# A change to a kernel

A Trainium2 kernel in raw Bass. Each change is traced through the code before it is run; then its result is given, and at the end why.

## The inputs

From the reference program:

~~~python
D_MODEL = 1024
BATCH = 1
SEQ = 1024
DEPTH = 2
DEC_BATCH = 8
DEC_SEQ = 8
PAST_LEN = 8192
PAGE_SIZE = 128
N_MIXERS = 2
N_ATT_LAYERS = (DEPTH + 1) // 2
N_DN_LAYERS = DEPTH // 2
EPS = 1e-6
N_HEADS = 8
HEAD_DIM = D_MODEL // N_HEADS
N_KV_HEADS = 2
GROUP = N_HEADS // N_KV_HEADS
ATT_WIDTH = N_HEADS * HEAD_DIM
IDX_HEADS = 8
IDX_DIM = 64
TOPK_MAX = 256
Q_BLOCK = 128
ATT_SIZES = (ATT_WIDTH, N_KV_HEADS * HEAD_DIM, N_KV_HEADS * HEAD_DIM, IDX_HEADS * IDX_DIM, IDX_DIM, IDX_HEADS, ATT_WIDTH)
ATT_IN = 2 * ATT_WIDTH + 2 * N_KV_HEADS * HEAD_DIM + IDX_HEADS * IDX_DIM + IDX_DIM + IDX_HEADS
DN_HEADS = 8
DN_DK = 128
DN_DV = 128
DN_WIDTH = DN_HEADS * DN_DV
CONV_W = 4
CONV_DIM = 2 * DN_HEADS * DN_DK + DN_WIDTH
CHUNK = 64
DN_IN = CONV_DIM + DN_WIDTH + 2 * DN_HEADS
kernel_name = 'dsa_gated_deltanet_hybrid_step'
_drawn_inputs = setup_inputs
def setup_inputs(seed: int = 0) -> dict:
    key = jax.random.key(seed)
    ks = jax.random.split(key, 24)
    n_pages = PAST_LEN // PAGE_SIZE
    n_pool = (5 * DEC_BATCH * n_pages) // 4
    def nrm(k, shape, scale=1.0):
        return scale * jax.random.normal(k, shape, jnp.float32)
    page_table = jax.random.permutation(ks[7], n_pool)[: DEC_BATCH * n_pages].reshape(DEC_BATCH, n_pages).astype(jnp.int32)
    dt = jnp.exp(jax.random.uniform(ks[20], (N_DN_LAYERS, DN_HEADS), jnp.float32, np.log(1e-3), np.log(1e-1)))
    return {
        'x_prompt': nrm(ks[0], (BATCH, SEQ, D_MODEL)),
        'x_sample': nrm(ks[1], (DEC_BATCH, DEC_SEQ, D_MODEL)),
        'cache_k': nrm(ks[2], (n_pool, PAGE_SIZE, N_ATT_LAYERS, N_KV_HEADS, HEAD_DIM)),
        'cache_v': nrm(ks[3], (n_pool, PAGE_SIZE, N_ATT_LAYERS, N_KV_HEADS, HEAD_DIM)),
        'cache_idx_k': nrm(ks[4], (n_pool, PAGE_SIZE, N_ATT_LAYERS, IDX_DIM)),
        'state_dn_S': nrm(ks[5], (DEC_BATCH, N_DN_LAYERS, DN_HEADS, DN_DK, DN_DV), 0.1),
        'state_dn_conv': nrm(ks[6], (DEC_BATCH, N_DN_LAYERS, CONV_W - 1, CONV_DIM)),
        'page_table': page_table,
        'att_norm': 1.0 + nrm(ks[8], (N_ATT_LAYERS, D_MODEL), 0.05),
        'att_w_in': nrm(ks[9], (N_ATT_LAYERS, D_MODEL, ATT_IN), D_MODEL ** -0.5),
        'att_q_gain': 1.0 + nrm(ks[10], (N_ATT_LAYERS, HEAD_DIM), 0.05),
        'att_k_gain': 1.0 + nrm(ks[11], (N_ATT_LAYERS, HEAD_DIM), 0.05),
        'att_ik_gain': 1.0 + nrm(ks[12], (N_ATT_LAYERS, IDX_DIM), 0.05),
        'att_w_out': nrm(ks[13], (N_ATT_LAYERS, ATT_WIDTH, D_MODEL), ATT_WIDTH ** -0.5),
        'dn_norm': 1.0 + nrm(ks[14], (N_DN_LAYERS, D_MODEL), 0.05),
        'dn_w_in': nrm(ks[15], (N_DN_LAYERS, D_MODEL, DN_IN), D_MODEL ** -0.5),
        'dn_conv_w': nrm(ks[16], (N_DN_LAYERS, CONV_W, CONV_DIM), CONV_W ** -0.5),
        'dn_A_log': jnp.log(jax.random.uniform(ks[17], (N_DN_LAYERS, DN_HEADS), jnp.float32, 1.0, 16.0)),
        'dn_dt_bias': dt + jnp.log(-jnp.expm1(-dt)),
        'dn_o_gain': 1.0 + nrm(ks[18], (N_DN_LAYERS, DN_DV), 0.05),
        'dn_w_out': nrm(ks[19], (N_DN_LAYERS, DN_WIDTH, D_MODEL), DN_WIDTH ** -0.5),
    }
def setup_inputs(seed=0):
    import zlib
    import numpy as np
    out = dict(_drawn_inputs(seed))
    spreads = {}
    factors = {'att_q_gain': 8.0}
    for name, (base, spread) in spreads.items():
        noise = np.random.default_rng([zlib.crc32(name.encode()), seed]).standard_normal(out[name].shape)
        drawn = base * np.exp(spread * noise) if base else spread * noise
        out[name] = __import__('jax').numpy.asarray(drawn.astype(out[name].dtype))
    for name, factor in factors.items():
        out[name] = (out[name] * factor).astype(out[name].dtype)
    return out
~~~

## The kernel

This version passes the check below. Parts that the changes do not touch are left out, as marked.

~~~python
from contextlib import ExitStack
import numpy as np
import concourse.bass as bass
from concourse import mybir
F32 = mybir.dt.float32
I32 = mybir.dt.int32
U32 = mybir.dt.uint32
ALU = mybir.AluOpType
ACT = mybir.ActivationFunctionType
AX = mybir.AxisListType
P = 128
DM = 1024
KT = DM // P
SEQ = 1024
NT = SEQ // P + 1
ROWS = NT * P
DB, DS = 8, 8
NS = DB * DS
PAST = 8192
PAGE = 128
NPG = PAST // PAGE
POOLN = 640
H, G, HD = 8, 2, 128
GRP = H // G
IH, ID = 8, 64
TOPK = 256
EPS = 1e-6
NB = SEQ // P
FREE = TOPK // P
KM = [P * i * (i + 1) // 2 for i in range(NB + 1)]
CONV = 3072
CW_TAPS = 4
BIG = 1e30
# ... lines 34 to 42 stand in the diff
WR = 3
KEYS, RPG = 16, 8
SEQ_ORDER = (0, 1, 4, 5, 2, 3, 6, 7)
NGI = PAST // (KEYS * P)
# ... lines 47 to 60 left out
def chain(eng, sem):
    n = [0]
    def link(ins):
        n[0] += 1
        ins.then_inc(sem, 1)
        eng.wait_ge(sem, n[0])
    return link
# ... lines 68 to 70 left out
    return [(h, a, cw) for h in range(IH) for a in range(0, w, cw)]
def prompt_topk(keep, junk, dve, link):
# ... lines 73 to 103 stand in the diff
        link(dve.scalar_tensor_tensor(same, upto, room[:, s:s + 1], same, ALU.is_le, ALU.mult))
# ... lines 105 to 116 stand in the diff
    NTRIO = NT // 3
    XR = 3
    NEW = DS // 2
    with ExitStack() as ctx:
        def sb(name, shape, dt=F32):
            return ctx.enter_context(nc.sbuf_tensor(name, shape, dt))
        def sem(name):
            return new_sem(nc, env, "ix_" + name)
# ... lines 125 to 129 left out
        junk = sb("junk_x", [P, DM])
# ... lines 131 to 136 left out
        topj = sb("junk_topk", [P, 2 * 4 * P])
# ... lines 138 to 144 left out
        mhalf = sb("mhalf", [P, 1])
        pti = sb("pt_int", [16, DB * NGI], I32)
        ptf = sb("pt_f", [16, DB * NGI])
# ... lines 148 to 156 left out
        ident, xnT, ikT, iw_nat, key_mask = (keep[k] for k in ("ident", "xnT", "ikT", "iw_nat", "key_mask"))
# ... lines 158 to 173 left out
        parts = [(i,) + q for i in range(FREE, NB) for q in parts_of(i)]
# ... lines 175 to 177 left out
        block = ctx.enter_context(nc.Block())
# ... lines 179 to 220 left out
        def _(pool):
# ... lines 222 to 225 left out
            def rms_x(n):
# ... lines 227 to 231 left out
                pool.tensor_tensor(rsx[:, par, :], msx[:, par, :], mhalf[:], ALU.pow).then_inc(rsx_ok, 1)
            def rms_ik(n):
# ... lines 234 to 238 left out
                pool.tensor_tensor(rsi[rows(n), par, :], msi[rows(n), par, :], mhalf[rows(n), :], ALU.pow).then_inc(rsi_ok, 1)
# ... lines 240 to 317 left out
        def _(act):
            def square_x(n):
# ... lines 320 to 325 left out
                act.activation(junk[:], x[:, n % XR, :], ACT.Square, accum_out=ssx[:, par, :]).then_inc(ssx_ok, 1)
# ... lines 327 to 332 left out
            def take_keys(n):
# ... lines 334 to 343 left out
                act.activation(junk_i[rows(n), :], ikr[rows(n), n % 2, :], ACT.Square, accum_out=ssi[rows(n), n % 2, :]).then_inc(ssi_ok, 1)
# ... lines 345 to 380 left out
        def _(dve):
            link = chain(dve, dch)
            toplink = env["topk_chain"]["link"] = chain(dve, env["topk_chain"]["sem"])
            topk = prompt_topk(keep, topj, dve, toplink)
# ... lines 385 to 414 left out
            dve.tensor_copy(ptf[:], pti[:]).then_inc(ptf_ok, 1)
# ... lines 416 to 460 left out
def sample_scores(nc, env):
    d, keep = env["dram"], env["keep"]
# ... lines 463 to 466 left out
    with ExitStack() as ctx:
        def sb(name, shape, dt=F32):
            return ctx.enter_context(nc.sbuf_tensor(name, shape, dt))
        def sem(name):
            return new_sem(nc, env, name)
        cmn = sb("new_causal", [P, NEW])
        kTs = sb("kTs", [P, 4, CW])
        rl = sb("relu_s", [P, RB, 2, CW])
        junk = sb("junk_topk_s", [P, 2 * 8 * P])
        tps = ctx.enter_context(nc.psum_tensor("tps", [P, 2, 4, P], F32))
        sps = ctx.enter_context(nc.psum_tensor("sps", [P, 2, 2, CW], F32))
        rps = ctx.enter_context(nc.psum_tensor("rps", [P, 2, CW], F32))
        ident, scores, bd, wred, ikn, kraw = (keep[k] for k in ("ident", "scores", "iq_blockdiag", "iw_reduce", "ik_new", "kraw"))
# ... lines 480 to 499 left out
        block = ctx.enter_context(nc.Block())
# ... lines 501 to 599 left out
def head_project(nc, env, between):
    d, keep = env["dram"], env["keep"]
    m, NC, ACC = NT, 5, 6
    QK = (H + G) * HD
    with ExitStack() as ctx:
        def sb(name, shape, dt=F32):
            return ctx.enter_context(nc.sbuf_tensor(name, shape, dt))
        def sem(name):
            return new_sem(nc, env, "hp_" + name)
# ... lines 609 to 612 left out
        gqc = sb("gq_col", [P, 1])
        raw = sb("raw", [P, 2, QK])
        sq = sb("sq", [P, (H + G) // 2, HD])
        sgate = sb("sgate", [P, 2, DM])
        qTb = sb("qTb", [P, H, P])
        junk = sb("junk_topk_h", [P, 2 * 8 * P])
        ssh = sb("ssh", [P, 2, H + G])
        msh = sb("msh", [P, 2, H + G])
        rsh = sb("rsh", [P, 2, H + G])
        mhalf = sb("mhalf_h", [P, H + G])
        tpb = ctx.enter_context(nc.psum_tensor("tpb", [P, 2, 4, P], F32))
# ... lines 624 to 649 left out
        block = ctx.enter_context(nc.Block())
        @block.gpsimd
        def _(pool):
            link = chain(pool, pool_chain)
            link(pool.memset(mhalf[:], -0.5))
            def rms_heads(n):
# ... lines 656 to 662 left out
                pool.tensor_tensor(rsh[q, par, :], msh[q, par, :], mhalf[q, :], ALU.pow).then_inc(rsh_ok, 1)
                if n >= 1:
                    pool.wait_ge(rsh_ok, n + 1)
                    pool.tensor_scalar(keep["q_scale"][:, n - 1, :], rsh[:, par, 0:H], -1.0, None, ALU.mult).then_inc(qsc_ok, 1)
# ... lines 667 to 670 left out
        def _(sp):
# ... lines 672 to 674 left out
            def store(n):
# ... lines 676 to 679 left out
                sp.dma_start(d["k_all"][out, :], raw[q, par, DM:QK]).then_inc(st[par], 16)
# ... lines 681 to 687 left out
            def first_block():
# ... lines 689 to 692 left out
                sp.dma_start(blk["gate"][:, 0, :], d["gate_d"][row, :]).then_inc(first_gate, 16)
# ... lines 694 to 760 left out
        def _(act):
# ... lines 762 to 850 left out
                        squares(n)
            for u in range(3):
# ... lines 853 to 864 stand in the diff
                for h in range(0 if n == 0 else H, H + G):
                    r = raw[q, par, h * HD:(h + 1) * HD]
                    ins = dve.scalar_tensor_tensor(r, r, rsh[q, par, h:h + 1], (gqs if h < H else gk)[q, :], ALU.mult, ALU.mult)
                ins.then_inc(nat_ok, 1)
            def gate(n, c):
                q = rows(n)
                v = sgate[q, n % 2, (c - 3) * 512:(c - 2) * 512]
                dve.wait_ge(tanh_ok, gate_at[n, c])
                dve.scalar_tensor_tensor(v, v, 1.0, acc[q, at[n, c] % ACC, :], ALU.add, ALU.mult).then_inc(acc_rd, 1)
            def gate_samples():
                v = sgate[:, 0, 0:512]
                dve.wait_ge(tanh_ok, gate_at[0, 2])
                dve.scalar_tensor_tensor(v, v, 1.0, acc[:, at[0, 2] % ACC, :], ALU.add, ALU.mult).then_inc(acc_rd, 1)
# ... lines 878 to 895 stand in the diff
                gate(n, 3)
                gate(n, 4)
def selection_homes(home):
    rows, at = {}, 4224
    for name, parts, width, dt in (("idxf", P, TOPK, F32), ("pg2", P, TOPK, F32), ("phys2", P, 2 * TOPK, F32), ("pti", P, NPG // 2, I32), ("ptf", P, NPG // 2, F32),
                                   ("off", P, 1, F32), ("rv", NS, TOPK, F32), ("ri", NS, TOPK, F32), ("take", NS, TOPK, F32), ("key", NS, TOPK, F32),
                                   ("keyi", NS, TOPK, I32), ("pgi", NS, TOPK, I32), ("ofi", NS, TOPK, I32), ("pg", NS, TOPK, F32), ("of", NS, TOPK, F32), ("phys", NS, TOPK, F32)):
# ... lines 903 to 906 left out
def extraction(env, sem):
    keep = env["keep"]
    scores, top_v, top_i = keep["scores"], keep["top_v"], keep["top_i"]
    state = {}
    def run(dve, first, last):
        link = state.setdefault("link", chain(dve, sem))
# ... lines 913 to 922 left out
def prompt_attend(nc, env, between):
    d, keep = env["dram"], env["keep"]
    ident, kT, v_nat, key_mask, wo = (keep[k] for k in ("ident", "kT", "v_nat", "key_mask", "wo"))
    NH = NB * H
    LR = 3
    OG_AT, Y_AT, RES_AT = 3, 4, 5
    SQUARE_AT, NORM_AT = 3, 6
    with ExitStack() as ctx:
        def sb(name, shape, dt=F32):
            return ctx.enter_context(nc.sbuf_tensor(name, shape, dt))
        def sem(name):
            return new_sem(nc, env, name)
        q, gate, x, og = (keep["first_blk"][k] for k in ("q", "gate", "x", "og"))
        lm = sb("lm", [P, LR, SEQ])
        nmx = sb("nmx_blk", [P, H])
        rs = sb("rs_blk", [P, H])
        ri = sb("ri_blk", [P, H])
# ... lines 940 to 944 left out
        nxt, ss, rss = keep["dn_ahead"], keep["dn_ss"], keep["dn_rs"]
        mhalf = sb("mhalf_pa", [P, 1])
        x1_in, ss_ok, rs_ok, xn_ok = [env["stores"]["dx_in0"], env["stores"]["dx_in1"]], *(env["stores"][k] for k in ("dss_ok", "drs_ok", "dxn_ok"))
        gx_in = sem("gx_in")
        half_ok = sem("half_pa")
        once = env["stores"]["pa_once"]
        q_in, g_in, xb_in = ([s, sem(t)] for s, t in zip(env["first_blk"], ("q_in1", "g_in1", "xb_in1")))
# ... lines 952 to 954 left out
        exp_ok = sem("p_ok")
        tp_done = sem("tpb_done")
# ... lines 957 to 963 stand in the diff
        turns = []
        for s in range(NH + 1):
            i, h = divmod(s, H)
            if s + 2 < NH:
                uses.append(("l", s + 2))
            if (h == OG_AT and 1 <= i) or s == NH:
                turns.append(("og", i - 1 if s < NH else NB - 1))
# ... lines 971 to 982 left out
            return tp_at[t] + (2 if t[0] == "og" else (tiles(t[1]) + 3) // 4)
        block = ctx.enter_context(nc.Block())
        @block.sync
        def _(sp):
# ... lines 987 to 990 left out
            def load_gate(i):
                sp.dma_start(gate[:, i % 2, :], d["gate_d"][rows(i), :]).then_inc(g_in[i % 2], 16)
# ... lines 993 to 998 left out
            for i in range(NB):
# ... lines 1000 to 1006 stand in the diff
                if i + 2 < NB:
                    sp.wait_ge(y_out[i % 2], 16 * (i // 2 + 1))
                    load_x(i + 2)
                if i < 2:
                    sp.dma_start(nxt[:, i, :], d["y1_d"][rows(i), :]).then_inc(x1_in[i], 16)
                if i == NORM_AT - 2:
                    sp.wait_ge(ss_ok, 2)
                    sp.dma_start(nxt[:, 2, :], d["dn_norm"][0:1, :].partition_broadcast(P)).then_inc(gx_in, 16)
                    sp.dma_start(keep["w_z0"][:], d["dn_w_in"].rearrange("l (k p) n -> p (l k) n", p=P)[:, :, CONV:CONV + 512]).then_inc(env["stores"]["wz_in0"], 16)
            for u in range(2):
# ... lines 1017 to 1029 stand in the diff
                n = at[u]
                if n >= 2:
# ... lines 1032 to 1034 left out
            def logits(hc):
                i, h = divmod(hc, H)
# ... lines 1037 to 1051 left out
            def turn_probs(hc):
                pe.wait_ge(exp_ok, hc + 1)
                turn(("p", hc), lm[:, hc % LR, :], tiles(hc))
            def weigh(hc):
                g = hc % H // GRP
                pe.wait_ge(tp_evac, turned(("p", hc)))
                if hc >= 2:
                    pe.wait_ge(o_taken, hc - 1)
                for k in range(tiles(hc)):
                    ins = pe.matmul(ops[:, hc % 2, 0:HD], pT[:, hc % 2, k, :], v_nat[:, k + 1, g * HD:(g + 1) * HD],
# ... lines 1062 to 1068 stand in the diff
                pe.wait_ge(tp_evac, turned(("og", i)))
                if i == 0:
                    pe.wait_ge(once, 16)
                for a in range(0, DM, 512):
# ... lines 1073 to 1092 left out
        def _(act):
            def exps(hc):
                h, w = hc % H, tiles(hc) * P
                act.wait_ge(lm_ok, hc + 1)
                act.activation(lm[:, hc % LR, 0:w], lm[:, hc % LR, 0:w], ACT.Exp, bias=nmx[:, h:h + 1], scale=-1.0,
                               accum_out=rs[:, h:h + 1]).then_inc(exp_ok, 1)
# ... lines 1099 to 1109 left out
            def take_out(hc):
                i, h = divmod(hc, H)
                act.wait_ge(o_done, hc + 1)
                if i >= 2 and h == 0:
                    act.wait_ge(tp_done, turned(("og", i - 2)))
                act.copy(og[:, i % 2, h * HD:(h + 1) * HD], ops[:, hc % 2, 0:HD]).then_inc(o_taken, 1)
            exps(0)
            for hc in range(NH):
# ... lines 1118 to 1120 left out
                if i == SQUARE_AT and h in (6, 7):
# ... lines 1122 to 1125 left out
                    act.activation(nxt[:, 2, :], nxt[:, t, :], ACT.Square, accum_out=ss[:, t, :]).then_inc(ss_ok, 1)
# ... lines 1127 to 1135 left out
        def _(dve):
            link = chain(dve, dv)
            def masked(hc):
                i, h = divmod(hc, H)
# ... lines 1140 to 1142 left out
                    dve.wait_ge(tp_done, turned(("p", hc - LR)))
                if hc >= H:
# ... lines 1145 to 1159 stand in the diff
                dve.wait_ge(ring_done, at["y", i] + 1)
# ... lines 1161 to 1167 stand in the diff
            for hc in range(NH):
                i, h = divmod(hc, H)
                if hc + 2 < NH:
# ... lines 1171 to 1178 stand in the diff
                    dve.wait_ge(gx_in, 16)
                    dve.scalar_tensor_tensor(nxt[:, t, :], nxt[:, t, :], rss[:, t, :], nxt[:, 2, :], ALU.mult, ALU.mult).then_inc(xn_ok, 1)
                between(dve, NX_P + int((NX_B - NX_P) * ahead / total + 0.5), NX_P + int((NX_B - NX_P) * (ahead + span(hc)) / total + 0.5))
# ... lines 1182 to 1188 left out
        for n, (key, reader) in enumerate(uses):
# ... lines 1190 to 1201 left out
def dn_inputs(nc, env, between):
    d, keep = env["dram"], env["keep"]
# ... lines 1204 to 1206 left out
    with ExitStack() as ctx:
        def sb(name, shape, dt=F32):
            return ctx.enter_context(nc.sbuf_tensor(name, shape, dt))
        def sem(name):
            return new_sem(nc, env, name)
# ... lines 1212 to 1214 left out
        junk = sb("junk_dn", [P, DM])
# ... lines 1216 to 1219 left out
        ss, rs = keep["dn_ss"], keep["dn_rs"]
        mhalf = sb("mhalf_dn", [P, 1])
# ... lines 1222 to 1232 left out
        pch = sem("pool_chain_dn")
        w_in, cw_in = env["w_ch_in"], env["cw_in"]
        sel, sel_in, top_v, top_i = keep["sel"], env["sel_in"], keep["top_v"], keep["top_i"]
        block = ctx.enter_context(nc.Block())
        @block.sync
        def _(sp):
# ... lines 1239 to 1252 left out
            for n in range(NB):
                if n == 2:
                    sp.dma_start(sel["off"], d["c_parity"]).then_inc(sel_in, 16)
                    for b in range(DB):
                        for u in range(2):
                            sp.dma_start(sel["pti"][u * NS + b * DS:u * NS + (b + 1) * DS, :],
                                         d["page_table"][b:b + 1, u * NPG // 2:(u + 1) * NPG // 2].partition_broadcast(DS)).then_inc(sel_in, 16)
# ... lines 1260 to 1271 left out
        def _(pool):
            link = chain(pool, pch)
            link(pool.memset(mhalf[:], -0.5))
            def rms(n):
                pool.wait_ge(ss_ok, n + 1)
                link(pool.tensor_scalar(ss[:, n % 2, :], ss[:, n % 2, :], 1.0 / DM, EPS, ALU.mult, ALU.add))
                pool.tensor_tensor(rs[:, n % 2, :], ss[:, n % 2, :], mhalf[:], ALU.pow).then_inc(rs_ok, 1)
# ... lines 1279 to 1281 left out
            for n in range(NB):
# ... lines 1283 to 1287 left out
                pool.tensor_tensor(gz[:, n % 2, :].rearrange("p (h e) -> p h e", h=H), th[:, n % 2, :].rearrange("p (h e) -> p h e", h=H),
                                   go[:].unsqueeze(1).broadcast_to([P, H, HD]), ALU.mult).then_inc(gz_ok, 1)
# ... lines 1290 to 1320 left out
        def _(act):
            def square(n):
# ... lines 1323 to 1327 left out
                act.activation(junk[:], x[n % XR], ACT.Square, accum_out=ss[:, n % 2, :]).then_inc(ss_ok, 1)
# ... lines 1329 to 1346 left out
        def _(dve):
            link = chain(dve, env["sel_chain"])
            def merged():
                dve.wait_ge(sel_in, 16 * (1 + 2 * DB))
                link(dve.tensor_copy(sel["idxf"], top_i[:]))
                link(dve.tensor_scalar(sel["idxf"], sel["idxf"], 2.0, sel["off"], ALU.mult, ALU.add))
                link(dve.tensor_copy(sel["rv"], top_v[NS:P, ::-1]))
                link(dve.tensor_copy(sel["ri"], sel["idxf"][NS:P, ::-1]))
                link(dve.tensor_tensor(sel["take"], sel["idxf"][0:NS, :], sel["ri"], ALU.is_lt))
                link(dve.tensor_tensor(sel["key"], top_v[0:NS, :], sel["rv"], ALU.is_equal))
                link(dve.tensor_tensor(sel["take"], sel["take"], sel["key"], ALU.mult))
                link(dve.tensor_tensor(sel["key"], top_v[0:NS, :], sel["rv"], ALU.is_gt))
                link(dve.tensor_tensor(sel["take"], sel["take"], sel["key"], ALU.max))
                link(dve.tensor_tensor(sel["key"], sel["idxf"][0:NS, :], sel["ri"], ALU.subtract))
                link(dve.tensor_tensor(sel["key"], sel["key"], sel["take"], ALU.mult))
                link(dve.tensor_tensor(sel["key"], sel["key"], sel["ri"], ALU.add))
                link(dve.tensor_copy(sel["keyi"], sel["key"]))
                link(dve.tensor_scalar(sel["pgi"], sel["keyi"], 7, None, ALU.arith_shift_right))
                link(dve.tensor_scalar(sel["ofi"], sel["keyi"], 127, None, ALU.bitwise_and))
                link(dve.tensor_copy(sel["pg"], sel["pgi"]))
                dve.tensor_copy(sel["of"], sel["ofi"])
                dve.tensor_copy(sel["ptf"], sel["pti"])
                dve.tensor_copy(sel["pg2"][0:NS, :], sel["pg"])
                link(dve.tensor_scalar(sel["pg2"][NS:, :], sel["pg"], float(-NPG // 2), None, ALU.add))
# ... lines 1371 to 1386 stand in the diff
    top_v, top_i = keep["top_v"], keep["top_i"]
    w, cw_n, ba, al, dtb = (keep[k] for k in ("w_ch", "conv_w_nat", "ba", "a_log", "dt_bias"))
    beta, g_dec = keep["beta"][:, 1:, :], keep["g"][:, 1:, :]
    NCH = CONV // P
# ... lines 1391 to 1395 left out
    QUADS = NS // STRIPS
    DIAG = 32 + H
# ... lines 1398 to 1406 stand in the diff
        return t * QT + STRIPS * (i % STRIPS) + i // STRIPS
    weight = [1 + (QT + AHEAD <= j < NS) for j in range(NU)]
    def point(j):
        return FIRST + (LAST - FIRST) * sum(weight[:j]) // sum(weight)
# ... lines 1411 to 1413 left out
    with ExitStack() as ctx:
        def sb(name, shape, dt=F32):
            return ctx.enter_context(nc.sbuf_tensor(name, shape, dt))
        def sem(name):
            return new_sem(nc, env, name)
        t1 = sb("t1_g", [P, NB, H])
        t2 = sb("t2_g", [P, NB, H])
        xp = sb("x_pad", [P, 2, 3 + SEQ])
        tail = sb("tail", [P, 3, NCH])
        nb = sb("new_buf", [3 * NCH, P])
# ... lines 1424 to 1432 stand in the diff
        hit = keep["scores"][0:NS, 0:DS * TOPK].rearrange("p (s k) -> p s k", k=TOPK)
# ... lines 1434 to 1436 left out
        mask_s = sb("mask_s", [P, 4, TOPK])
# ... lines 1438 to 1455 left out
        rs = sb("rs", [P, 1])
# ... lines 1457 to 1465 left out
        cw_t, cw_ok, zero_ok, x_ok, tail_ok, tail_t, nb_ok, conv_ok, th_ok, silu_ok = (
            sem("ch_" + s) for s in ("cw_t", "cw_ok", "zero_ok", "x_ok", "tail_ok", "tail_t", "nb_ok", "conv_ok", "th_ok", "silu_ok"))
# ... lines 1468 to 1470 left out
        mk_in, phys_ok, row_t, row_ok, mask_done, mask_ok = (sem("sel_" + s) for s in ("mk_in", "phys_ok", "row_t", "row_ok", "mask_done", "mask_ok"))
# ... lines 1472 to 1476 left out
        block = ctx.enter_context(nc.Block())
# ... lines 1478 to 1480 left out
        def _(sp):
# ... lines 1482 to 1516 left out
            for s in st:
# ... lines 1518 to 1524 stand in the diff
                if j >= KR:
# ... lines 1526 to 1544 left out
        def _(pe):
# ... lines 1546 to 1552 left out
            def row_turns():
                pe.wait_ge(phys_ok, 1)
# ... lines 1555 to 1557 left out
            def mask(t):
# ... lines 1559 to 1561 left out
                pe.matmul(lgt[:, TOPK:TOPK + 32], eq[:, t, :], selb[:].rearrange("p a b -> p (a b)"), start=True, stop=True).then_inc(mask_done, 1)
# ... lines 1563 to 1591 left out
            def turn_probs(t):
# ... lines 1593 to 1599 left out
                pe.transpose(lgt[0:32, 256:256 + P], pr[:, TOPK:TOPK + 32], ident[:]).then_inc(pt_done, 1)
# ... lines 1601 to 1666 left out
        def _(act):
            def take_half(c, s):
                act.wait_ge(mm, 2 * c + s + 1)
                if s == 0:
                    act.wait_ge(zero_ok, 1)
                    if c >= 2:
                        act.wait_ge(conv_ok, c - 1)
                act.copy(xp[:, c % 2, 3 + s * 512:3 + (s + 1) * 512], acc[:, s, :]).then_inc(x_ok, 1)
                if s == 1:
                    act.wait_ge(x_ok, 2 * c + 2)
                    act.copy(tail[:, :, c], xp[:, c % 2, SEQ:]).then_inc(tail_ok, 1)
            def gate(c):
                act.wait_ge(conv_ok, c + 1)
                if c >= 1:
                    act.wait_ge(silu_ok, c)
                act.activation(th[:], y[:, c % YR, :], ACT.Tanh).then_inc(th_ok, 1)
# ... lines 1683 to 1696 left out
            def unit(j):
# ... lines 1698 to 1701 left out
                for t in range(NQT):
                    b = QT * (t + 1)
                    if j == b:
# ... lines 1705 to 1707 left out
                        act.activation(pr[:], lg[:], ACT.Exp, bias=mx[:], accum_out=rs[:]).then_inc(ex_ok, 1)
# ... lines 1709 to 1728 left out
        def _(dve):
# ... lines 1730 to 1746 left out
                ins.then_inc(conv_ok, 1)
            def gated_conv(c):
# ... lines 1749 to 1762 stand in the diff
                link(dve.tensor_tensor(phys, phys, phys2[0:NS, 0, :], ALU.add))
                dve.scalar_tensor_tensor(phys, phys, float(PAGE), of, ALU.mult, ALU.add).then_inc(phys_ok, 1)
# ... lines 1765 to 1775 left out
            def masks():
                dve.wait_ge(mk_in, 32)
                for t in range(NQT):
                    dve.wait_ge(mask_done, t + 1)
                    dve.tensor_copy(mask_s[:, t, :], lgt[:, 0:TOPK])
                    dve.tensor_tensor(mask_n[:, t, :], lgt[:, TOPK:TOPK + 32], cmn[:], ALU.add).then_inc(mask_ok, 1)
# ... lines 1782 to 1806 left out
            def normed(t):
                dve.wait_ge(ex_ok, t + 1)
                link(dve.reciprocal(rs[:], rs[:]))
                dve.tensor_scalar(pr[:], pr[:], rs[:], None, ALU.mult).then_inc(pr_ok, 1)
# ... lines 1811 to 1818 left out
            def gated(t):
                dve.wait_ge(ot_done, t + 1)
                for g in range(G):
                    hh = slice(g * GRP, (g + 1) * GRP)
                    ins = dve.tensor_tensor(og[:, hh, t * QT:(t + 1) * QT], op[:, t % 2, (2 + g) * HD:(3 + g) * HD].rearrange("p (q h) -> p h q", h=H)[:, hh, :],
                                            gT[:, hh, t * QT:(t + 1) * QT], ALU.mult)
                ins.then_inc(o_ok, 1)
# ... lines 1826 to 1839 left out
            def step_sizes():
                link(dve.tensor_tensor(t1[:], ba[:, :, H:], dtb[:].unsqueeze(1).broadcast_to([P, NB, H]), ALU.add))
                dve.scalar_tensor_tensor(t2[:], t1[:], -1.0, t1[:], ALU.mult, ALU.max).then_inc(gb, 1)
            def decays():
                dve.wait_ge(ga, 1)
                link(dve.tensor_scalar(beta, beta, 1.0, None, ALU.add))
                link(dve.reciprocal(beta, beta))
# ... lines 1847 to 1854 stand in the diff
                if c >= 1:
                    gated_conv(c - 1)
# ... lines 1857 to 1875 left out
def dn_sample(nc, env):
    d, keep = env["dram"], env["keep"]
    ident, cw = keep["ident"], keep["conv_w"]
    NCH = CONV // P
    SEG = CW_TAPS - 1 + DS
# ... lines 1881 to 1884 left out
    with ExitStack() as ctx:
        def sb(name, shape, dt=F32):
            return ctx.enter_context(nc.sbuf_tensor(name, shape, dt))
        def sem(name):
            return new_sem(nc, env, "sm_" + name)
# ... lines 1890 to 1900 left out
        ss = sb("ss_s", [NS, 1])
        rs = sb("rs_s", [P, 1])
        mhalf = sb("mhalf_s", [NS, 1])
# ... lines 1904 to 1908 left out
        xp = sb("x_pad_s", [P, NCH, DB, SEG])
# ... lines 1910 to 1914 left out
        junk = th[0:NS, :]
# ... lines 1916 to 1929 left out
        ga, gb, ach, dch, pch = (sem(s) for s in ("ga", "gb", "act_chain", "dve_chain", "pool_chain"))
        nb_out, front_in, q1_in, gy1_in, ss_in = (env["stores"][k] for k in ("nbs_out", "front_in", "q1_in", "gy1_in", "ss_in"))
        block = ctx.enter_context(nc.Block())
        wv = d["dn_w_in"].rearrange("l (k p) n -> p (l k) n", p=P)
        @block.sync
        def _(sp):
# ... lines 1936 to 1944 left out
            sp.dma_start(w_ba[:], wv[:, :, CONV + DM:CONV + DM + 16]).then_inc(wb_in, 16)
            for u in range(3, NR):
                load(u)
            sp.dma_start(wz[:], wv[:, :, CONV:CONV + DM]).then_inc(wz_in, 16)
# ... lines 1949 to 1965 left out
        def _(pool):
# ... lines 1967 to 1974 left out
            pool.tensor_tensor(rs[0:NS, :], ss[:], mhalf[:], ALU.pow).then_inc(rs_ok, 1)
            pool.wait_ge(rs_ok, 2)
            pool.tensor_scalar(rsh[:], rs[:], 0.5, None, ALU.mult).then_inc(rs_ok, 1)
# ... lines 1978 to 1986 left out
            for c in range(2):
                v = th[0:NS, c * 512:(c + 1) * 512].rearrange("p (h e) -> p h e", h=H // 2)
                pool.wait_ge(z_rd, c + 1)
                pool.tensor_tensor(v, v, go[:].unsqueeze(1).broadcast_to([NS, H // 2, HD]), ALU.mult).then_inc(gz_ok, 1)
# ... lines 1991 to 2083 left out
        def _(dve):
# ... lines 2085 to 2109 left out
            def gated(n):
                cs = slice(n * CG, (n + 1) * CG)
                dve.wait_ge(tanh_ok, n + 1)
                dve.scalar_tensor_tensor(y[:, cs, :], thc[:, cs, :], 1.0, y[:, cs, :], ALU.add, ALU.mult).then_inc(silu_ok, 1)
# ... lines 2114 to 2133 left out
def dn_scan(nc, env):
    d, keep = env["dram"], env["keep"]
# ... lines 2136 to 2138 left out
    with ExitStack() as ctx:
        def sb(name, shape, dt=F32):
            return ctx.enter_context(nc.sbuf_tensor(name, shape, dt))
        def sem(name):
            return new_sem(nc, env, "sc_" + name)
        wo = keep["home"][:].rearrange("p (h n) -> p h n", h=H)
        S = sb("S_p", [P, H, HD])
# ... lines 2146 to 2178 left out
        mhalf = sb("mhalf_o", [P, H])
# ... lines 2180 to 2191 left out
        wo_in, qs_ok, half_ok = sem("wo_in"), sem("qs_ok"), sem("half_ok")
# ... lines 2193 to 2202 left out
        sq_ok, ssr_ok, rso_ok, og_ok, kdm_ok, gsel_ok, s_zero = (
# ... lines 2204 to 2206 left out
        dch, pch = sem("dve_chain"), sem("pool_chain")
        def steps(n):
            return (1, 2) if n == 0 else (4, 5, 6)
        def last(n):
# ... lines 2211 to 2309 left out
        block = ctx.enter_context(nc.Block())
# ... lines 2311 to 2362 left out
        def _(pe):
# ... lines 2364 to 2408 left out
            def first(n):
# ... lines 2410 to 2672 left out
        def _(dve):
# ... lines 2674 to 2711 left out
            def first(n):
# ... lines 2713 to 2802 left out
            def gated(n):
                p = n % 2
                dve.wait_ge(rso_ok, n + 1)
                if n == 1:
                    dve.wait_ge(gy1_in, 32)
                if n >= 2:
                    dve.wait_ge(gz_in[p], loads(n))
                for h in range(H):
                    if h == HG:
                        ins.then_inc(half_ok, 1)
                    ins = dve.scalar_tensor_tensor(o[:, h, :], o[:, h, :], rso[:, h:h + 1], gz[p][:, h * HD:(h + 1) * HD], ALU.mult, ALU.mult)
                ins.then_inc(og_ok, 1)
                if n == NT - 1:
                    states(n)
# ... lines 2817 to 2842 left out
    q, hh = p // 8, p % 8
# ... lines 2844 to 2859 left out
def build(nc, d):
    with ExitStack() as ctx:
        def sb(name, shape, dt=F32, c=ctx):
            return c.enter_context(nc.sbuf_tensor(name, shape, dt))
        keep = {"ident": sb("ident", [P, P]), "beta": sb("beta", [P, NT, H]), "g": sb("g", [P, NT, H])}
# ... lines 2865 to 2867 left out
        env = {"dram": d, "keep": keep, "stores": stores, "sems": []}
        late = ctx.enter_context(ExitStack())
        for name, shape, dt in (("top_v", [P, TOPK], F32), ("top_i", [P, TOPK], U32), ("og_s", [P, H, NS], F32), ("kT_new", [P, G, NS], F32),
                                ("xnT", [P, KT, NS + SEQ], F32)):
            keep[name] = late.enter_context(nc.sbuf_tensor(name, shape, dt, side="right"))
        keep["xT"] = keep["xnT"][:, :, NS:]
        late_rows = ctx.enter_context(ExitStack())
# ... lines 2875 to 2882 stand in the diff
            env["wa_in"] = [new_sem(nc, env, f"wa_in{i}") for i in range(2)]
            extract = extraction(env, stores["extract"])
            with ExitStack() as index:
                for name, shape, dt in (("ikT", [P, NS + SEQ], F32), ("iw_nat", [P, NT, IH], F32), ("iq_blockdiag", [P, DB, 64], F32), ("iw_reduce", [P, DB // 2, 32], F32),
                                        ("ik_new", [P, DB, DS // 2], F32), ("idx_page", [P, DB, NGI], U32), ("kraw", [P, RING, KEYS, ID], F32)):
                    keep[name] = sb(name, shape, dt, index)
# ... lines 2889 to 2939 left out
    ins = {k: v for k, v in a.items() if k not in ("x_sample", "x_prompt")}
# ... lines 2941 to 2964 left out
~~~

## The check

Each version is built for the chip and then run in the instruction-level simulator with its race detector on. The run must end, and the outputs must be finite and agree with the reference within bounds. A version can fail by a data race, a semaphore race, a deadlock, NaN or inf, wrong values, a read of memory that it has not written, or a refusal by the build. The simulator fills memory that was never written with NaN and refuses most reads of bytes that still belong to an earlier tile.

## Change 1, to the kernel above

~~~diff
--- before.py
+++ after.py
@@ -34,9 +34,9 @@
 Q0, K0, V0 = 0, 1024, 1280
 IQ0, IK0, IW0, G0 = 1536, 2048, 2112, 2120
 ATT_IN = 3144
-PAIRS = ((2, 3), (4, 5), (6, 7))
-UNITS = 34
-TOPK_IN = {"index": (0, 4), "index_late": (4, 15), "sample_scores": (15, 52), "heads": (52, 66), "heads_late": (66, 102)}
+GROUPS = ((2, 3), (4, 5, 6, 7))
+SEARCH = [(group, k) for group in GROUPS for k in range(32 + len(group))]
+TOPK_IN = {"index": (0, 4), "index_late": (4, 15), "sample_scores": (15, 45), "heads": (45, 54), "heads_gate": (54, 55), "heads_late": (55, len(SEARCH))}
 NX = 3 * TOPK // 8
 NX_P, NX_B = 28, 70
 NX_C = 0
@@ -73,31 +73,30 @@
     def block(i):
         return keep["key_mask"][:, KM[i]:KM[i + 1]]
     cnt, rej, cand, room = (keep[k] for k in ("bs_cnt", "bs_rej", "bs_cand", "bs_room"))
-    def count(pair, op, thr):
-        a = 0
-        for s, i in enumerate(pair):
-            w = (i + 1) * P
-            ins = dve.tensor_scalar(junk[:, a:a + w], block(i), thr(s), 0.0, op, ALU.add, accum_out=cnt[:, s:s + 1])
-            a += w
+    def count(group, op, thr):
+        for s, i in enumerate(group):
+            ins = dve.tensor_scalar(junk[:, 0:(i + 1) * P], block(i), thr(s), 0.0, op, ALU.add, accum_out=cnt[:, s:s + 1])
         link(ins)
     def value(s):
         return cand[:, s:s + 1].bitcast(F32)
-    def bit(pair, k):
+    def bit(group, k):
+        m = slice(0, len(group))
         if k == 0:
-            count(pair, ALU.is_ge, lambda s: 0.0)
-            link(dve.tensor_scalar(rej[:], cnt[:], float(TOPK), -1.0, ALU.is_lt, ALU.mult))
-            link(dve.tensor_scalar(cand[:], rej[:], 1 << 30, None, ALU.bitwise_xor))
+            count(group, ALU.is_ge, lambda s: 0.0)
+            link(dve.tensor_scalar(rej[:, m], cnt[:, m], float(TOPK), -1.0, ALU.is_lt, ALU.mult))
+            link(dve.tensor_scalar(cand[:, m], rej[:, m], 1 << 30, None, ALU.bitwise_xor))
         else:
             b = 31 - k
-            count(pair, ALU.is_ge, value)
-            link(dve.tensor_scalar(rej[:], cnt[:], float(TOPK), float(1 << b), ALU.is_lt, ALU.mult))
+            count(group, ALU.is_ge, value)
+            link(dve.tensor_scalar(rej[:, m], cnt[:, m], float(TOPK), float(1 << b), ALU.is_lt, ALU.mult))
             nxt = 1 << (b - 1) if b else 0
-            link(dve.scalar_tensor_tensor(cand[:], cand[:], nxt, rej[:], ALU.bitwise_xor, ALU.bitwise_xor))
-    def choose(pair, s):
+            link(dve.scalar_tensor_tensor(cand[:, m], cand[:, m], nxt, rej[:, m], ALU.bitwise_xor, ALU.bitwise_xor))
+    def choose(group, s):
+        m = slice(0, len(group))
         if s == 0:
-            count(pair, ALU.is_gt, value)
-            link(dve.tensor_scalar(room[:], cnt[:], -1.0, float(TOPK), ALU.mult, ALU.add))
-        v, w = block(pair[s]), (pair[s] + 1) * P
+            count(group, ALU.is_gt, value)
+            link(dve.tensor_scalar(room[:, m], cnt[:, m], -1.0, float(TOPK), ALU.mult, ALU.add))
+        v, w = block(group[s]), (group[s] + 1) * P
         same, upto = junk[:, 0:w], junk[:, w:2 * w]
         link(dve.tensor_scalar(same, v, value(s), None, ALU.is_equal))
         link(dve.tensor_tensor_scan(upto, same, same, 0.0, ALU.add, ALU.bypass))
@@ -105,12 +104,11 @@
         link(dve.scalar_tensor_tensor(v, v, value(s), same, ALU.is_gt, ALU.add))
         link(dve.tensor_scalar(v, v, -1.0, BIG, ALU.add, ALU.mult))
     def run(first, last):
-        for n in range(first, min(last, len(PAIRS) * UNITS)):
-            pair, k = PAIRS[n // UNITS], n % UNITS
+        for group, k in SEARCH[first:last]:
             if k < 32:
-                bit(pair, k)
+                bit(group, k)
             else:
-                choose(pair, k - 32)
+                choose(group, k - 32)
     return run
 def index_project(nc, env):
     d, keep = env["dram"], env["keep"]
@@ -853,12 +851,12 @@
                 evac(m - 1, u)
         @block.vector
         def _(dve):
+            topk = prompt_topk(keep, junk, dve, env["topk_chain"]["link"])
+            topk(*TOPK_IN["heads"])
             dve.wait_ge(const_in, 48)
             dve.tensor_scalar(gqc[:], gqc[:], HD ** -0.5, None, ALU.mult)
             dve.tensor_scalar(gqs[:], gq[:], HD ** -0.5, None, ALU.mult).then_inc(gains_ok, 1)
             dve.wait_ge(gains_ok, 1)
-            topk = prompt_topk(keep, junk, dve, env["topk_chain"]["link"])
-            topk(*TOPK_IN["heads"])
             def norms(n):
                 q, par = rows(n), n % 2
                 dve.wait_ge(rsh_ok, n + 1)
@@ -878,18 +876,22 @@
             norms(0)
             norms(1)
             gate_samples()
-            for c in (3, 4):
-                gate(1, c)
-            parts, (u0, u1) = 2 * (m - 3), TOPK_IN["heads_late"]
-            search = 2 * (u1 - u0)
+            gate(1, 3)
+            topk(*TOPK_IN["heads_gate"])
+            gate(1, 4)
+            parts, (u0, u1) = 2 * (m - 3) + 1, TOPK_IN["heads_late"]
+            share = [1 if SEARCH[n][1] < 32 else 2 for n in range(u0, u1)] + [1] * NX_P
+            due = [sum(share[:n]) * parts // sum(share) for n in range(len(share))]
             def beside(k):
-                a, e = ((search + 3 * NX_P) * q // parts for q in (k, k + 1))
-                topk(u0 + min(a, search) // 2, u0 + min(e, search) // 2)
-                between(dve, max(a - search, 0) // 3, max(e - search, 0) // 3)
+                search = [u0 + n for n in range(u1 - u0) if due[n] == k]
+                rounds = [n for n in range(NX_P) if due[u1 - u0 + n] == k]
+                if search:
+                    topk(search[0], search[-1] + 1)
+                if rounds:
+                    between(dve, rounds[0], rounds[-1] + 1)
             for n in range(2, m):
                 k = 2 * (n - 2)
-                if n < m - 1:
-                    beside(k)
+                beside(k)
                 norms(n)
                 if n < m - 1:
                     beside(k + 1)
@@ -957,7 +959,9 @@
         tp_evac = sem("tpb_evac")
         o_done = sem("ob_done")
         o_taken = sem("ob_taken")
-        og_ok = sem("og_ok")
+        og_ok, og_last, ri_ok = sem("og_ok"), sem("og_last"), sem("ri_ok")
+        pch = sem("pool_chain_pa")
+        LAST_HALF = 2 * NB - 1
         y_out = [env["stores"][f"y1_out{u}"] for u in range(2)]
         dv = sem("dve_chain_pa")
         uses = [("l", 0), ("l", 1)]
@@ -1000,7 +1004,7 @@
                 if i + 2 < NB:
                     sp.wait_ge(ring_done, at["l", i * H + H - 1] + 1)
                     load_q(i + 2)
-                    sp.wait_ge(og_ok, (i + 1) * H)
+                    sp.wait_ge(og_ok, 2 * (i + 1))
                     load_gate(i + 2)
                 sp.wait_ge(y_ok, i + 1)
                 sp.dma_start(d["y1_d"][(i + 1) * P:(i + 2) * P, :], x[:, i % 2, :]).then_inc(y_out[i % 2], 16)
@@ -1017,13 +1021,28 @@
                 sp.wait_ge(y_out[u], 16 * (NB // 2))
         @block.gpsimd
         def _(pool):
-            pool.memset(mhalf[:], -0.5).then_inc(half_ok, 1)
-            pool.wait_ge(half_ok, 1)
-            for t in range(2):
+            link = chain(pool, pch)
+            link(pool.memset(mhalf[:], -0.5))
+            def gated(k):
+                i, u = divmod(k, 2)
+                hh = slice(4 * u, 4 * u + 4)
+                v = og[:, i % 2, 512 * u:512 * (u + 1)]
+                if u == 0:
+                    pool.wait_ge(g_in[i % 2], 16 * (i // 2 + 1))
+                pool.wait_ge(o_taken, 4 * k + 4)
+                link(pool.tensor_tensor(v, v, gate[:, i % 2, 512 * u:512 * (u + 1)], ALU.mult))
+                pool.wait_ge(ri_ok, k + 1)
+                v = v.rearrange("p (h e) -> p h e", e=HD)
+                pool.tensor_tensor(v, v, ri[:, hh].unsqueeze(2).broadcast_to([P, 4, HD]), ALU.mult).then_inc(og_ok, 1)
+            def rms(t):
                 pool.wait_ge(ss_ok, t + 1)
-                pool.tensor_scalar(ss[:, t, :], ss[:, t, :], 1.0 / DM, EPS, ALU.mult, ALU.add).then_inc(half_ok, 1)
-                pool.wait_ge(half_ok, t + 2)
+                link(pool.tensor_scalar(ss[:, t, :], ss[:, t, :], 1.0 / DM, EPS, ALU.mult, ALU.add))
                 pool.tensor_tensor(rss[:, t, :], ss[:, t, :], mhalf[:], ALU.pow).then_inc(rs_ok, 1)
+            for k in range(LAST_HALF):
+                gated(k)
+                if k == 2 * SQUARE_AT + 2:
+                    rms(0)
+                    rms(1)
         @block.tensor
         def _(pe):
             def claim(u):
@@ -1062,7 +1081,9 @@
                                     start=(k == 0), stop=(k == tiles(hc) - 1))
                 ins.then_inc(o_done, 1)
             def turn_out(i):
-                pe.wait_ge(og_ok, (i + 1) * H)
+                pe.wait_ge(og_ok, min(2 * (i + 1), LAST_HALF))
+                if i == NB - 1:
+                    pe.wait_ge(og_last, 4)
                 turn(("og", i), og[:, i % 2, :], H)
             def out_proj(i):
                 dst = claim(("y", i))
@@ -1145,15 +1166,22 @@
                     dve.wait_ge(exp_ok, hc - H + 1)
                 dve.tensor_tensor_reduce(lm[:, hc % LR, 0:w], ring[:, at["l", hc] % 2, 0:w], key_mask[:, KM[i]:KM[i] + w],
                                          keep["q_scale"][:, i, h:h + 1], 3e38, ALU.add, ALU.min, nmx[:, h:h + 1]).then_inc(lm_ok, 1)
+            def inverse(k):
+                u = k % 2
+                dve.wait_ge(exp_ok, 4 * k + 4)
+                if k >= 2:
+                    dve.wait_ge(og_ok, k - 1)
+                dve.reciprocal(ri[:, 4 * u:4 * u + 4], rs[:, 4 * u:4 * u + 4]).then_inc(ri_ok, 1)
             def normed(hc):
                 i, h = divmod(hc, H)
-                if h == 0:
+                if hc == 4 * LAST_HALF:
+                    dve.wait_ge(og_ok, LAST_HALF - 1)
                     dve.wait_ge(g_in[i % 2], 16 * (i // 2 + 1))
                 dve.wait_ge(exp_ok, hc + 1)
                 link(dve.reciprocal(ri[:, h:h + 1], rs[:, h:h + 1]))
                 dve.wait_ge(o_taken, hc + 1)
                 dve.scalar_tensor_tensor(og[:, i % 2, h * HD:(h + 1) * HD], og[:, i % 2, h * HD:(h + 1) * HD], ri[:, h:h + 1],
-                                         gate[:, i % 2, h * HD:(h + 1) * HD], ALU.mult, ALU.mult).then_inc(og_ok, 1)
+                                         gate[:, i % 2, h * HD:(h + 1) * HD], ALU.mult, ALU.mult).then_inc(og_last, 1)
             def residual(i):
                 xv = x[:, i % 2, :]
                 dve.wait_ge(xb_in[i % 2], 16 * (i // 2 + 1))
@@ -1161,7 +1189,7 @@
                 dve.tensor_tensor(xv, xv, ring[:, at["y", i] % 2, :], ALU.add).then_inc(y_ok, 1)
             def span(hc):
                 i, h = divmod(hc, H)
-                return (0.55 * (i + 1) if i >= 3 else 0.0) + (24.75 if i >= 1 and h == Y_AT else 0.0)
+                return (0.5 * i + 0.28 if i >= 3 else 0.0) + (13.9 if i >= 1 and h == Y_AT else 0.0)
             total, ahead = sum(span(hc) for hc in range(NH)), 0.0
             masked(0)
             masked(1)
@@ -1171,8 +1199,10 @@
                     masked(hc + 2)
                 if i >= 1 and h == RES_AT:
                     residual(i - 1)
-                if hc >= 2:
+                if hc - 2 >= 4 * LAST_HALF:
                     normed(hc - 2)
+                elif hc >= 2 and (hc - 2) % 4 == 3:
+                    inverse((hc - 2) // 4)
                 if i == NORM_AT and h in (6, 7):
                     t = h - 6
                     dve.wait_ge(rs_ok, t + 1)
@@ -1371,16 +1401,34 @@
             def norm(n):
                 dve.wait_ge(rs_ok, n + 1)
                 dve.scalar_tensor_tensor(x[n % XR], x[n % XR], rs[:, n % 2, :], gx, ALU.mult, ALU.mult).then_inc(xn_ok, 1)
+            def rounds(k):
+                a, e = (NX_B + (NX - NX_B) * q // (2 * NB - 2) for q in (k, k + 1))
+                between(dve, a, e)
             for n in range(NB):
+                if n < NB - 1:
+                    rounds(2 * n)
                 if n + 2 < NB:
                     norm(n + 2)
-                between(dve, NX_B + (NX - NX_C - NX_B) * min(n, NB - 1) // (NB - 1), NX_B + (NX - NX_C - NX_B) * min(n + 1, NB - 1) // (NB - 1))
+                if n < NB - 1:
+                    rounds(2 * n + 1)
+                else:
+                    merged()
                 dve.wait_ge(th_ok, 2 * n + 2)
                 for c in range(2):
                     v = th[:, n % 2, c * 512:(c + 1) * 512]
                     ins = dve.scalar_tensor_tensor(v, v, 1.0, acc[:, 3 * (n % 2) + c, :], ALU.add, ALU.mult)
                 ins.then_inc(z_rd, 1)
-            merged()
+            page_rows(keep, sel, dve, link, 0)
+def page_rows(keep, sel, dve, link, u):
+    found = keep["scores"][:, 0:NPG // 4 * TOPK].rearrange("p (g k) -> p g k", k=TOPK)
+    phys2 = sel["phys2"].rearrange("p (u k) -> p u k", u=2)
+    for g in range(NPG // 4):
+        n = u * NPG // 4 + g
+        ins = dve.tensor_scalar(found[:, g, :], sel["pg2"], float(n), sel["ptf"][:, n:n + 1], ALU.is_equal, ALU.mult)
+    link(ins)
+    for g in (8, 4, 2):
+        link(dve.tensor_tensor(found[:, 0:g, :], found[:, 0:g, :], found[:, g:2 * g, :], ALU.add))
+    link(dve.tensor_tensor(phys2[:, u, :], found[:, 0, :], found[:, 1, :], ALU.add))
 def conv_attend(nc, env, between):
     d, keep = env["dram"], env["keep"]
     ident, xT, kTn, cw, og = (keep[k] for k in ("ident", "xT", "kT_new", "conv_w", "og_s"))
@@ -1398,9 +1446,9 @@
     PROBS, WEIGH, OUT, AHEAD = 2, 4, 2, 4
     NU = NS + QT + WEIGH + OUT
     POINTS = 4 * NCH
-    FIRST = 14
+    FIRST = 10
     LAST = POINTS - 4
-    ROWS_AT, MASKS_AT = 9, 13
+    ROWS_AT, MASKS_AT = 6, 13
     GATES_AT = 4
     def query(j):
         t, i = divmod(j, QT)
@@ -1424,9 +1472,8 @@
         y = sb("y_ch", [P, YR, SEQ])
         th = sb("th_ch", [P, SEQ])
         sel = keep["sel"]
-        key, of, phys, pg2, ptf = (sel[k] for k in ("key", "of", "phys", "pg2", "ptf"))
+        key, of, phys = (sel[k] for k in ("key", "of", "phys"))
         phys2 = sel["phys2"].rearrange("p (u k) -> p u k", u=2)
-        found = keep["scores"][:, 0:NPG // 4 * TOPK].rearrange("p (g k) -> p g k", k=TOPK)
         bias = sb("slot_bias", [NS, TOPK])
         seln = sb("sel_new", [NS, DS])
         selb = sb("sel_bias", [NS, 4, DS])
@@ -1518,7 +1565,8 @@
                 sp.wait_ge(s, 16 * NCH // YR)
         @block.gpsimd
         def _(pool):
-            pool.memset(xp[:], 0.0).then_inc(zero_ok, 1)
+            pool.memset(xp[:, :, 0:CW_TAPS - 1], 0.0).then_inc(zero_ok, 1)
+            pool.wait_ge(phys_ok, 1)
             pool.memset(qpad[:], 0.0)
             pool.memset(ppad[:], 0.0).then_inc(pad_ok, 1)
             def keys(j):
@@ -1749,14 +1797,6 @@
                 yv = y[:, c % YR, :]
                 dve.wait_ge(th_ok, c + 1)
                 dve.scalar_tensor_tensor(yv, th[:], 1.0, yv, ALU.add, ALU.mult).then_inc(silu_ok, 1)
-            def page_rows(u):
-                for g in range(NPG // 4):
-                    n = u * NPG // 4 + g
-                    ins = dve.tensor_scalar(found[:, g, :], pg2, float(n), ptf[:, n:n + 1], ALU.is_equal, ALU.mult)
-                link(ins)
-                for g in (8, 4, 2):
-                    link(dve.tensor_tensor(found[:, 0:g, :], found[:, 0:g, :], found[:, g:2 * g, :], ALU.add))
-                link(dve.tensor_tensor(phys2[:, u, :], found[:, 0, :], found[:, 1, :], ALU.add))
             def rows():
                 link(dve.tensor_tensor(phys2[:, 0, :], phys2[:, 0, :], phys2[:, 1, :], ALU.add))
                 link(dve.tensor_copy(phys, phys2[NS:, 0, :]))
@@ -1847,8 +1887,7 @@
                 dve.wait_ge(ga, 2)
                 link(dve.scalar_tensor_tensor(t1[:], t1[:], 0.0, t2[:], ALU.max, ALU.add))
                 dve.scalar_tensor_tensor(g_dec, t1[:], -1.0, al[:].unsqueeze(1).broadcast_to([P, NB, H]), ALU.mult, ALU.mult)
-            page_rows(0)
-            page_rows(1)
+            page_rows(keep, sel, dve, link, 1)
             rows()
             for c in range(NCH):
                 attend(4 * c, 4 * c + 2)
@@ -2875,8 +2914,8 @@
         keep["scores"] = late_rows.enter_context(nc.sbuf_tensor("scores", [P, PAST // 2 + DS // 2], F32, side="right"))
         with ExitStack() as att:
             for name, shape, dt in (("kT", [P, G, SEQ], F32), ("v_nat", [P, NT, G * HD], F32),
-                                    ("key_mask", [P, KM[NB]], F32), ("bs_cnt", [P, 2], F32),
-                                    ("bs_rej", [P, 2], I32), ("bs_cand", [P, 2], I32), ("bs_room", [P, 2], F32), ("q_scale", [P, NB, H], F32)):
+                                    ("key_mask", [P, KM[NB]], F32), ("bs_cnt", [P, 4], F32),
+                                    ("bs_rej", [P, 4], I32), ("bs_cand", [P, 4], I32), ("bs_room", [P, 4], F32), ("q_scale", [P, NB, H], F32)):
                 keep[name] = sb(name, shape, dt, att)
             env["topk_chain"] = {"sem": new_sem(nc, env, "topk_chain")}
             env["k_in"] = [new_sem(nc, env, f"k_in{i}") for i in range(RING)]
~~~

### Trace

1. The diff in order.
   - Constants: `PAIRS`/`UNITS` become `GROUPS`/`SEARCH`, and `TOPK_IN` is re-cut.
   - `prompt_topk`: every `count` writes `junk[:, 0:w]`; the small ops use columns `m`.
   - `head_project`: `topk` is issued earlier, `heads_gate` is new, and there are 13 parts.
   - `prompt_attend`: gating moves to Pool (`og`, `gate`, `ri`; semaphores `og_ok`, `og_last`, `ri_ok`, `pch`), and DVE gets `inverse`.
   - `dn_inputs`: half-step rounds, an earlier `merged`, and `page_rows(0)`.
   - `conv_attend`: `FIRST` 14 to 10, `ROWS_AT` 9 to 6, a smaller `xp` memset, and a Pool wait on `phys_ok`.
   - `build`: `bs_*` grow from 2 to 4 columns.

2. Search coverage. Group (2,3) gives 32+2=34 entries and (4,5,6,7) gives 36, so `len(SEARCH)`=70. The ranges 0-4, 4-15, 15-45, 45-54, 54-55, 55-70 are contiguous. Index 34 is k=0 of the second group, 54 is k=20, and 69 is k=35, which is `choose` s=3. Every block gets 32 bits and one choose.

3. Do the buffers hold it? In the index phase `topj` has 1024 columns and only blocks 2 and 3 are counted, at most 512 wide. `junk_topk_s` and `junk_topk_h` have 2048. `choose` on block 7 uses `junk[:, w:2*w]` = 1024:2048, exactly the end. `cnt[:, s:s+1]` with s=3 needs four columns, which `build` now gives. For group (2,3) the slice `m` is 0:2, so unwritten columns 2 and 3 are never read. At k=0 of the four-wide group, `rej` and `cand` 0:4 are written before `value(s)` reads them.

4. Are blocks 6 and 7 ready at unit 34, now in `sample_scores`? `parts` in `index_project` runs over `range(FREE, NB)`, all blocks through 7, and that phase precedes this one. The producing lines are left out; the printed structure gives no missing block.

5. Does reusing `junk[:, 0:w]` four times with one link race? The values are never read from `junk`. All four writers are on VectorE, and the Trainium skill describes that queue as strict FIFO with a drain gap between ops. Its warning concerns read-after-write, and `cnt` is read only after `link(ins)` on the last of the four. Whether the detector objects to an unwaited overwrite on one engine is not printed; some risk stays. The later `same` write in `choose` comes behind linked ops.

6. `head_project` pacing. m=9, so parts = 2*6+1 = 13. `beside` runs with k=0..11 for n=2..7 and k=12 for n=8. The share has units 55..65 (k=21..31) at 1, which is 11, four chooses at 2, which is 8, and 28 rounds: sum 47. The last index gives 46*13//47 = 12, the first gives 0. `due` never decreases, so both lists are contiguous and all 15 units and 28 rounds are issued. `topk` before `const_in` touches neither `gqc` nor `gqs`.

7. Pool gating, first trip k=0: i=0, u=0. It waits `g_in[0]`≥16 and `o_taken`≥4 (heads 0..3 copied), multiplies by `gate`, and the link waits. Then `ri_ok`≥1, multiply by `ri[:, 0:4]` broadcast over 128, `og_ok` to 1. All operands are SBUF, legal for GpSimd, and shapes agree at [P,4,128]. Middle k=8: i=4, waits `g_in[0]`≥48, `o_taken`≥36; afterwards `rms(0)` and `rms(1)` run. Their `ss_ok` comes at block 3, and DVE needs `rs_ok` at block 6. Last k=14: i=7, u=0.

8. `ri` reuse. `inverse(k)` waits `og_ok`≥k-1, which means `gated(k-2)`, the last reader of the same columns, has ended. For k=2 that is `og_ok`≥1. The last half is DVE's: `normed(60)` waits `og_ok`≥14, so `gated(13)`, the last reader of columns 4:8, is done. `gated(14)` reads columns 0:4, disjoint.

9. Can ACT overwrite `rs` before `inverse` reads it? `inverse(k)` is issued at hc=4k+5 and reads heads 4k..4k+3. The overwriting `exps(4k+8)` waits `lm_ok`≥4k+9, incremented by `masked(4k+8)`, issued at hc=4k+6, after the inverse. In-order VectorE work closes it.

10. Counts and consumers. `og_ok` ends at 15. `turn_out(7)` waits min(16,15)=15 plus `og_last`≥4, and DVE gives four from `normed(60..63)`, two in the loop and two in left-out tail lines. For i≤6 the wait is 2(i+1)≤14. `load_gate(i+2)` waits `og_ok` 2(i+1), so both halves of the gate slot are read. Each counter has one incrementing engine.

11. Is there a cycle? PE's `turn_out(i-1)` at s=8i+3 needs `ri_ok` 2i, from `inverse(2i-1)` at DVE trip 8i+1. Before it DVE issues `masked(8i+3)`, whose logits PE issues at s=8i+1. Pool needs `o_taken` 8i, from products of the previous block. None of the printed waits needs the turn at 8i+3.

12. `dn_inputs`. Rounds go q=0..14 with 26*q//14, from 70 to 96; k=13 ends at 96=`NX`. So `merged` at n=7 sees complete `top_v`/`top_i`, and its `sel_in` DMAs are issued at n=2. It now writes `sel` before the last `th_ok`. The homes start at 4224 and need 1089+10*256=3649, ending at 7873, while `w_z0` of 8*512=4096 would end below 4224 if it shares the home; the allocation is left out. `page_rows(0)` overwrites 4096 columns of `scores`, no longer searched. `pg2` and `ptf` are finished by the closing link of `merged`. `phys2[:, 0]` survives for `rows()`.

13. `xp` memset now covers columns 0:3 only. `take_half` writes 3:515 and 515:1027, and `tail` reads 1024:1027 after `x_ok` 2c+2. Nothing unwritten is read. Pool's `phys_ok` wait is met by `rows()`, which DVE reaches after `page_rows(1)` with no printed wait on `pad_ok`.

14. `FIRST`=10 lies below `MASKS_AT`=13: do masks in `lgt` collide with queries? NU=86, weights sum to 130; query 16, the first softmax, sits at 10+82*16//130=20, after 13. `turn_probs(t)` writes `lgt` while tile t+1 is in progress, so `lgt` appears to be a turning buffer and not the running logits. The matmul lines are left out; the printed ones show no conflict.

15. Space: `bs_*` grow by 4*8=32 bytes. Three semaphores are added; the total cannot be formed.

16. Weighing: the riskiest new access is Pool's in-place product on `og` with `ri` beside DVE's rewrites, closed by `dve.wait_ge(og_ok, k - 1)`. What remains open is the repeated `junk` write and the earlier `FIRST` against left-out lines. No certain fault was found, so the forecast is a pass.

Verdict before the run: it passes the check (chance of passing: 73 in 100).

### Result

The version failed with a data race.

~~~text
RaceCondition: Single-core race (core 0)
WRITE(junk_topk) without proper synchronization with prior op WRITE(junk_topk) which is DVE instruction #77, but this WRITE is only synchronized with DVE instructions through #76.
Prior Instruction I-1323 : DVE TensorScalarPtr wait:S[topk_chain]>=3 out=[dt.float32@junk_topk_set:[[1024, 128], [1, 384]], dt.float32@bs_cnt_set:[[4, 128], [1, 1]]] in=[dt.float32@key_mask_set+384:[[4608, 128], [1, 384]], 0, 0] op0=AluOpType.is_ge reverse0=False op1=AluOpType.add reverse1=False apply_transpose=False is_tensor_scalar_addr=False is_scalar_tensor_tensor=False is_tensor_tensor_scan=False negate_second_output=False 
Current Instruction I-1324 : DVE TensorScalarPtr out=[dt.float32@junk_topk_set:[[1024, 128], [1, 512]], dt.float32@bs_cnt_set+1:[[4, 128], [1, 1]]] in=[dt.float32@key_mask_set+768:[[4608, 128], [1, 512]], 0, 0] op0=AluOpType.is_ge reverse0=False op1=AluOpType.add reverse1=False apply_transpose=False is_tensor_scalar_addr=False is_scalar_tensor_tensor=False is_tensor_tensor_scan=False negate_second_output=False  update:S[topk_chain]++1
~~~

## Why change 1 failed

Another version passed the same check. Against the failing version:

~~~diff
--- before.py
+++ after.py
@@ -74,8 +74,14 @@
         return keep["key_mask"][:, KM[i]:KM[i + 1]]
     cnt, rej, cand, room = (keep[k] for k in ("bs_cnt", "bs_rej", "bs_cand", "bs_room"))
     def count(group, op, thr):
+        a = 0
         for s, i in enumerate(group):
-            ins = dve.tensor_scalar(junk[:, 0:(i + 1) * P], block(i), thr(s), 0.0, op, ALU.add, accum_out=cnt[:, s:s + 1])
+            w = (i + 1) * P
+            if s == 3:
+                link(ins)
+                a = 0
+            ins = dve.tensor_scalar(junk[:, a:a + w], block(i), thr(s), 0.0, op, ALU.add, accum_out=cnt[:, s:s + 1])
+            a += w
         link(ins)
     def value(s):
         return cand[:, s:s + 1].bitcast(F32)
@@ -470,7 +476,7 @@
         cmn = sb("new_causal", [P, NEW])
         kTs = sb("kTs", [P, 4, CW])
         rl = sb("relu_s", [P, RB, 2, CW])
-        junk = sb("junk_topk_s", [P, 2 * 8 * P])
+        junk = sb("junk_topk_s", [P, 18 * P])
         tps = ctx.enter_context(nc.psum_tensor("tps", [P, 2, 4, P], F32))
         sps = ctx.enter_context(nc.psum_tensor("sps", [P, 2, 2, CW], F32))
         rps = ctx.enter_context(nc.psum_tensor("rps", [P, 2, CW], F32))
@@ -613,7 +619,7 @@
         sq = sb("sq", [P, (H + G) // 2, HD])
         sgate = sb("sgate", [P, 2, DM])
         qTb = sb("qTb", [P, H, P])
-        junk = sb("junk_topk_h", [P, 2 * 8 * P])
+        junk = sb("junk_topk_h", [P, 18 * P])
         ssh = sb("ssh", [P, 2, H + G])
         msh = sb("msh", [P, 2, H + G])
         rsh = sb("rsh", [P, 2, H + G])
~~~

The rule comes from the message: a VectorE write over bytes of an earlier VectorE write needs synchronisation, and queue order does not count. `count` now sends every block's elementwise output to `junk[:, 0:(i + 1) * P]` and calls `link(ins)` only after the loop. For group (2, 3) I-1323 writes columns 0:384 and I-1324 writes 0:512 with no wait of its own. The sources at `KM[2]`=384 and `KM[3]`=768 and the immediate threshold 0 identify bit k=0. I-1324 is synchronised only through #76, while I-1323 is #77.

The old `count` placed the outputs at 0:384 and 384:896 through the running offset `a`, which protected it. The repair restores `a`. For (4, 5, 6, 7) the first three outputs end at 640+768+896 = 2304 = `18 * P`, hence the larger buffers. At `s == 3` it links and resets `a`, so the 1024-wide output reuses column 0 after a wait. That removes the unordered overwrite itself.

On a chip the race would harm nothing, by the code: these `junk` values are never read, the counts go to separate `cnt` columns, and `choose` rewrites `same` after linked operations. Only the checker objects; no chip run.

The trace in hindsight. Step 5 went wrong. It found the overlapping writes that share one link, though it spoke only of the four-wide group and not of the pair (2, 3) that the message names, then leaned on "strict FIFO with a drain gap between ops", and noted that "Whether the detector objects to an unwaited overwrite on one engine is not printed". The skill's VectorE page calls that gap a start-to-start gap and not a data-visibility fence, though its measured cases are reads after writes. It does not rule on dead overwrites.

The printed code pointed to the answer in advance. The removed lines advanced `a` by `w` solely to keep apart count outputs that nobody reads, and `page_rows` shares one link only across disjoint `found[:, g, :]` outputs. `count` was the changed place that shared a link over overlapping bytes. Step 16 carried the point forward as open yet forecast a pass.

The capacity check in step 3 was sound only for the overlapping layout. The other concern left open, `FIRST` = 10, is also in the passing version, which met no failure in the simulator.

To carry over: when a change drops the offsets that kept scratch outputs apart, look for a wait or an explicit drain between each pair of overlapping writes, even when both are on VectorE and even if the bytes are never read; this checker reports the pair although the chip's results would not change.
